# Hybrid attention block with top-k index masking and routed expert FFN

A Trainium2 kernel in Tile, and a series of changes to it. Each change is traced through the code, then its result is given.

The kernel normalises eight 128-row tiles of x, transposes them, and keeps the result `hT` as F32R high and low parts, so that each index or value projection is three matmul passes per 128-row chunk. Index scores select 256 keys per row through a threshold search and become additive masks; two groups of eight heads then run `score_steps` and `value_steps`, and `out_part` projects the result back. `ffn_tile` normalises again and stores rows to `h2d` and `x2d`; a router picks two experts per token, builds `tab`, and each expert gathers its rows from `h2d`. Most working tiles share tag `u` with 47 slots of 4 KiB, while PSUM has four one-bank slots of tag `p` and two two-bank slots of tag `m`. Data dependencies on tiles order the engines, and `mm` additionally keeps matmuls in program order.

## The inputs

The reference program's inputs, by name, type and shape:

~~~text
x: float32 [1, 1024, 1024]
c: float32 [1, 1024]
w_ada: float32 [1, 1024, 6144]
b_ada: float32 [1, 6144]
g_mix: float32 [1, 1024]
w_in: float32 [1, 1024, 2896]
b_forget: float32 [1, 8]
g_out_a: float32 [1, 512]
g_out_b: float32 [1, 512]
w_out: float32 [1, 1024, 1024]
g_ffn: float32 [1, 1024]
w_group: float32 [1, 1024, 4]
b_group: float32 [1, 4]
w_router: float32 [1, 4, 1024, 8]
b_router: float32 [1, 4, 8]
w_gate: float32 [1, 32, 1024, 256]
w_up: float32 [1, 32, 1024, 256]
w_down: float32 [1, 32, 256, 1024]
g_final: float32 [1024]
~~~

## The kernel

This version passes the check below. Parts that the changes do not touch are left out, as marked.

~~~python
from contextlib import ExitStack
import concourse.bass as bass
import concourse.tile as tile
from concourse import mybir
from concourse._compat import with_exitstack
from concourse.masks import make_identity
F32 = mybir.dt.float32
F32R = mybir.dt.float32r
BF = mybir.dt.bfloat16
I32 = mybir.dt.int32
U16 = mybir.dt.uint16
AF = mybir.ActivationFunctionType
OP = mybir.AluOpType
AX = mybir.AxisListType
D = 1024
L = 1024
NT = 8
NK = 8
WIN = 2896
C_AQ, C_AK, C_AV, C_IQ, C_IK, C_IW, C_BQ, C_BK, C_BV, C_BF = (
    0, 512, 640, 768, 1280, 1344, 1352, 1864, 2376, 2888)
TOPK = 256
EPS = 1e-6
NEG = -3e38
BIG = float(2 ** 127)
NE = 32
FF = 256
FAR = 4096
def dap(t, off, ap):
    return bass.AP(tensor=t.tensor, offset=t.offset + off, ap=ap)
@with_exitstack
def hymba_block(ctx: ExitStack, tc: tile.TileContext, x, c, w_ada, b_ada, g_mix, w_in, b_forget,
# ... lines 33 to 35 left out
    V, S, G, T, Q = nc.vector, nc.scalar, nc.gpsimd, nc.tensor, nc.sync
    dbg = dbg or {}
    const = ctx.enter_context(tc.tile_pool(name="const", bufs=1))
    upool = ctx.enter_context(tc.tile_pool(name="u", bufs=1))
    small = ctx.enter_context(tc.tile_pool(name="small", bufs=1))
    psum = ctx.enter_context(tc.tile_pool(name="psum", bufs=1, space=bass.MemoryType.PSUM))
    dram = ctx.enter_context(tc.tile_pool(name="dram", bufs=1, space=bass.MemoryType.DRAM))
    NU = 47
    def u(name, dt=F32, shape=(128, 1024)):
        return upool.tile(list(shape), dt, name=name, tag="u", bufs=NU)
    def after(i, dep):
        tc.add_manual_dep(i.ins, dep.ins.name, mybir.DependencyInfo(
# ... lines 48 to 51 left out
    def paced(i):
        return after(i, at["pace"]) if "pace" in at else i
    def mm(*a, **k):
        i = tc.keep_in_program_order(T.matmul(*a, **k))
        at["pe"] = i
        return i
# ... lines 58 to 61 left out
    def half(name, dt=F32, shape=(128, 512)):
        return small.tile(list(shape), dt, name=name, tag="half", bufs=3)
    def ps1(name, shape=(128, 512), dt=F32):
        return psum.tile(list(shape), dt, name=name, tag="p", bufs=4)
    def ps2(name, shape=(128, 1024), dt=F32):
        return psum.tile(list(shape), dt, name=name, tag="m", bufs=2)
    def sm(name, shape, dt=F32, bufs=2):
        return small.tile(list(shape), dt, name=name, tag=name, bufs=bufs)
    def dump(name, ap):
        if name in dbg:
            Q.dma_start(dbg[name], ap)
    xt = [u(f"x{i}") for i in range(NT)]
    def load_x(i):
        Q.dma_start(xt[i], dap(x, i * 128 * D, [[D, 128], [1, D]]))
    for i in range(6):
        load_x(i)
    ct = const.tile([128, 8], F32, name="ct")
    G.dma_start(ct, dap(c, 0, [[8, 128], [1, 8]]))
    vt = const.tile([32, 128], F32, name="vt")
# ... lines 81 to 85 left out
    bfg = const.tile([128, 1], F32, name="bfg")
    G.dma_start(bfg[96:104], dap(b_forget, 0, [[1, 8], [1, 1]]))
    bt = half("bt", shape=(16, 128))
    G.dma_start(bt, dap(b_ada, 0, [[128, 16], [1, 128]]))
    identf = const.tile([128, 128], F32, name="identf")
    make_identity(nc, identf)
    identb = const.tile([128, 128], BF, name="identb")
    V.tensor_copy(identb, identf)
    ones = const.tile([128, 128], F32, name="ones")
    V.memset(ones, 1.0)
    diag = const.tile([128, 128], BF, name="diag")
    V.memset(diag, 0.0)
    G.affine_select(diag, diag, pattern=[[-1, 128]], compare_op=OP.is_ge, fill=-BIG, base=0,
                    channel_multiplier=1)
    diagT = const.tile([128, 128], BF, name="diagT")
    V.memset(diagT, 0.0)
    G.affine_select(diagT, diagT, pattern=[[1, 128]], compare_op=OP.is_ge, fill=-BIG, base=0,
                    channel_multiplier=-1)
    def rsqrt(dst, ssq, n, inv):
        v = sm("rs_v", [128, 8])
        a = sm("rs_a", [128, 8])
        b = sm("rs_b", [128, 8], I32)
        y = sm("rs_y", [128, 8])
        v, a, b, y = v[:, :n], a[:, :n], b[:, :n], y[:, :n]
        V.tensor_scalar(v, ssq, inv, EPS, op0=OP.mult, op1=OP.add)
        V.tensor_scalar(b, v.bitcast(I32), 1, None, op0=OP.logical_shift_right)
        V.tensor_scalar(y.bitcast(I32), b, -1.0, float(0x5f3759df), op0=OP.mult, op1=OP.add)
        for k in range(3):
            V.tensor_tensor(a, v, y, op=OP.mult)
            V.scalar_tensor_tensor(a, a, -0.5, y, op0=OP.mult, op1=OP.mult)
            V.scalar_tensor_tensor(dst if k == 2 else y, a, 1.5, y, op0=OP.add, op1=OP.mult)
    def ada_add(acc, w, j):
        if j == 0:
            return V.tensor_scalar(acc, w, cs[:, 0:1], None, op0=OP.mult)
        return V.scalar_tensor_tensor(acc, w, cs[:, j:j + 1], acc, op0=OP.mult, op1=OP.add)
    def ada_load(sec, rows=range(8)):
        ws = []
        for j in rows:
            w = u("wada")
            Q.dma_start(w, dap(w_ada, j * 6144 + sec * 1024, [[8 * 6144, 128], [1, 1024]]))
            ws.append(w)
        return ws
    def split(raw, name, shape=(128, 1024), eng=None, pin=False):
        hi = u(name + "h", F32R, shape)
        lo = u(name + "l", F32R, shape)
        two = S.activation(hi, raw, AF.Copy), (eng or V).tensor_sub(lo, raw, hi.bitcast(F32))
        if pin:
            for i in two:
                ko(i)
        return hi, lo
    A = const.tile([128, 8], F32, name="A")
    Sh = const.tile([128, 8], F32, name="Sh")
# ... lines 138 to 153 left out
    def squares(i):
        ko(S.activation(ps2("junk"), xt[i], AF.Square, accum_out=ssq[:, i:i + 1]))
    def scaled(i):
        ko(S.activation(xt[i], xt[i], AF.Copy, scale=rs[:, i:i + 1]))
    def turned(hf):
        for k in range(NK):
            p = ps1("ph")
            for i in range(4):
                tr(p[:, i * 128:(i + 1) * 128], xt[hf * 4 + i][:, k * 128:(k + 1) * 128], identf)
            ko(S.activation(xT[k][:, hf * 512:(hf + 1) * 512], p, AF.Copy))
    def column(p, sec, k):
        return mm(p[:, k:k + 1], acc[sec][:, k * 128:(k + 1) * 128], ones[:, 0:1], start=True, stop=True)
    cs = const.tile([128, 8], F32, name="cs")
# ... lines 167 to 170 left out
    for i in range(4):
        squares(i)
    rsqrt(rs[:, 0:4], ssq[:, 0:4], 4, 1.0 / D)
    for i in range(4):
        squares(i + 4)
        if i < 2:
            scaled(i)
    gcol = const.tile([128, 24], F32, name="gcol")
    pv = ps1("pv")
    tr(pv[:, 0:24], vt[0:24], identf[0:24, 0:24])
    V.tensor_copy(gcol, pv[:, 0:24])
    bcol = const.tile([128, 16], F32, name="bcol")
    tr(pv[:, 24:40], bt, identf[0:16, 0:16])
    V.tensor_copy(bcol, pv[:, 24:40])
    V.tensor_scalar(bcol[:, 8:16], bcol[:, 8:16], 1.0, None, op0=OP.add)
    for i in range(2, 4):
        scaled(i)
    turned(0)
    for j in range(8):
        ko(ada_add(acc[1], ada[1][j], j))
        if j == 1:
            rsqrt(rs[:, 4:8], ssq[:, 4:8], 4, 1.0 / D)
    for i in range(4, NT):
        scaled(i)
    turned(1)
    p = ps2("pcol")
    for k in range(NK):
        column(p, 1, k)
    for j in range(8):
        for q in range(4 if j == 7 else 1):
            sl = slice(q * 256, (q + 1) * 256) if j == 7 else slice(0, 1024)
            ko(ada_add(acc[0][:, sl], ada[0][j][:, sl], j))
        if j == 5:
# ... lines 204 to 206 left out
    for k in range(NK):
        column(pcols[k > 1], 0, k)
    hT = {0: [], 1: []}
    def shift(k):
        if k < NK:
            ko(V.tensor_tensor(Sh[:, k:k + 1], pcols[k > 1][:, k:k + 1], bcol[:, k:k + 1], op=OP.add))
    def parts(raw, name, shape):
        hi, lo = u(name + "h", F32R, shape), u(name + "l", F32R, shape)
        ko(S.activation(hi, raw, AF.Copy))
# ... lines 216 to 220 left out
    for k in range(NK):
        hi, lo, t = u(f"hh{k}", F32R), u(f"hl{k}", F32R), u("ht")
        if k % 2:
            ko(S.activation(t, xT[k], AF.Identity, scale=A[:, k:k + 1], bias=Sh[:, k:k + 1]))
        else:
            ko(V.tensor_scalar(t, xT[k], A[:, k:k + 1], Sh[:, k:k + 1], op0=OP.mult, op1=OP.add))
        ko(S.activation(hi, xT[k], AF.Identity, scale=A[:, k:k + 1], bias=Sh[:, k:k + 1]))
        shift(k + 2)
        ko(V.tensor_tensor(lo, t, hi.bitcast(F32), op=OP.subtract))
        hT[0].append(hi)
        hT[1].append(lo)
        if k == 0:
            g1s = parts(g1, "g1", (128, 8, 128))
        if k in (1, 3):
            wiqs.append(parts(wiqr[k // 2], "wiq", (128, 4, 256)))
    dump("hT0", hT[0][0].bitcast(F32))
    dump("hL0", hT[1][0].bitcast(F32))
    PASSES = ((0, 0), (0, 1), (1, 0))
    def load_w(name, runs, pin=False):
        res = []
        for j in range(2):
            raw = u(name + "r", shape=(128, 4, 256))
            o = 0
            for c0, n in runs:
                Q.dma_start(raw[:, :, o:o + n],
                            dap(w_in, j * 512 * WIN + c0, [[WIN, 128], [128 * WIN, 4], [1, n]]))
                o += n
            res.append(split(raw, name, (128, 4, 256), G, pin))
        return lambda k, part, sl: res[k // 4][part][:, k % 4, sl]
    def proj_T(w, n0, n):
        p = ps1("pp")
        i = 0
        for k in range(NK):
            for a, b in PASSES:
                at["mm"] = T.matmul(p[:, :n], w(k, a), hT[b][k][:, n0:n0 + n], start=(i == 0), stop=(i == 23))
                i += 1
        return p
    K1 = u("K1", F32R)
    K2 = [u("K2e", F32R), u("K2o", F32R)]
    G.memset(K2[0][64:128].bitcast(F32), 0.0)
    G.memset(K2[1][0:64].bitcast(F32), 0.0)
    tz = u("tz")
    pk = [ps1("pp"), ps1("pp")]
    pq = [ps2("pq"), ps2("pq")]
    def chunk(k):
        for hf in range(2):
            for a, b in PASSES:
                at["mm"] = mm(pk[hf], g1s[a][:, k, :], hT[b][k][:, hf * 512:(hf + 1) * 512],
                              start=(k == 0 and a == b), stop=(k == NK - 1 and a == 1))
    def chunk_q(k, m):
        for n0, n in ((256, 256), (512, 512)):
            for a, b in PASSES:
                at["mm"] = mm(pq[m][:, n0:n0 + n], wiqs[k // 4][a][:, k % 4, m * 128:(m + 1) * 128],
                              hT[b][k][:, n0:n0 + n], start=(k == 0 and a == b), stop=(k == NK - 1 and a == 1))
    for k in range(NK):
        chunk(k)
        if k > 1:
            chunk_q(k - 2, 0)
            chunk_q(k - 2, 1)
    for m in range(2):
        for k in (6, 7):
            chunk_q(k, m)
    for hf in range(2):
        sl = slice(hf * 512, (hf + 1) * 512)
        p = pk[hf]
        S.activation(K1[0:64, sl], p[0:64], AF.Copy)
        S.activation(K1[64:128, sl], p[0:64], AF.Copy)
        V.tensor_sub(K2[0][0:64, sl], p[0:64], K1[0:64, sl].bitcast(F32))
        V.tensor_sub(K2[1][64:128, sl], p[0:64], K1[0:64, sl].bitcast(F32))
        S.activation(tz[64:128, sl], p[64:128], AF.Copy)
    score, key = {}, {}
    def halves(i):
        return score[i].bitcast(U16).rearrange("p (w t) -> p w t", t=2)
    k76, k543 = u("k76", BF, (128, 2048)), u("k543", BF, (128, 2048))
    for i, t, o in ((7, k76, 0), (6, k76, 1024), (5, k543, 0), (4, k543, 768), (3, k543, 1408),
                    (2, half("k2", BF, (128, 1024)), 0)):
        key[i] = t[:, o:o + (i + 1) * 128]
    def index_group(g, w=None):
        Q1 = {}
        for m in range(2):
            e, o = g * 4 + m * 2, g * 4 + m * 2 + 1
            Q1[e] = u("Q1e", F32R)
            Q1[o] = u("Q1o", F32R)
            for n0, n in ((256, 256), (512, 512)):
                sl = slice(n0, n0 + n)
                p = proj_T(lambda k, a: w(k, a, slice(m * 128, (m + 1) * 128)), n0, n) if w else pq[m][:, sl]
                S.activation(Q1[e][0:64, sl], p[0:64, :n], AF.Copy)
                S.activation(Q1[o][64:128, sl], p[64:128, :n], AF.Copy)
                V.tensor_sub(Q1[e][64:128, sl], p[0:64, :n], Q1[e][0:64, sl].bitcast(F32))
                V.tensor_sub(Q1[o][0:64, sl], p[64:128, :n], Q1[o][64:128, sl].bitcast(F32))
        return Q1
    def index_scores(Q1, i):
        w_ = (i + 1) * 128
        if i not in score:
            if i == 2:
                both = u("score24")
                score[2], score[4] = both[:, 0:384], both[:, 384:1024]
            else:
                score[i] = u(f"score{i}", shape=(128, w_))
        for h in sorted(Q1):
            p = ps2("pidx")
            for n0 in range(0, w_, 512):
                n = min(512, w_ - n0)
                T.matmul(p[:, n0:n0 + n], Q1[h][:, i * 128:(i + 1) * 128], K1[:, n0:n0 + n],
                         start=True, stop=False)
                T.matmul(p[:, n0:n0 + n], Q1[h][:, i * 128:(i + 1) * 128], K2[h % 2][:, n0:n0 + n],
                         start=False, stop=True)
            r = u("relu", shape=(128, w_))
# ... lines 329 to 341 left out
    iw = const.tile([128, 64], F32, name="iw")
# ... lines 343 to 347 left out
    VG = [(C_AV, 128), (C_BV, 128)], [(C_BV + 128, 384)]
    def vtile(j, mark=None):
        t = u(f"VT{j}", shape=(128, 5, 192))
        m = G.memset(t[:, :, 64:128], 1.0)
        if mark is not None:
            after(m, mark)
        return t
    def vblock(j, t):
        b = j * NT + t
        return VT[b // 5][:, b % 5]
    def v_load(g):
        parts = []
        ng = sum(n for _, n in VG[g])
        kk = 1024 // ng
        for k0 in range(0, NK, kk):
            raw = u("wvr", shape=(128, kk, ng))
            o = 0
            for c0, n in VG[g]:
                Q.dma_start(raw[:, :, o:o + n], dap(w_in, k0 * 128 * WIN + c0, [[WIN, 128], [128 * WIN, kk], [1, n]]))
                o += n
            parts.append(split(raw, "wv", (128, kk, ng), G, True))
        return kk, ng, parts
    def v_tile(g, wv, t, hook=None):
        kk, ng, parts = wv
        p = ps1("pvv")
        i = 0
        for k in range(NK):
            for a, b in PASSES:
                at["mm"] = T.matmul(p[:, :ng], hT[a][k][:, t * 128:(t + 1) * 128], parts[k // kk][b][:, k % kk, :],
                                    start=(i == 0), stop=(i == 23))
                i += 1
        if hook:
            hook()
        for z in range(ng // 128):
            S.activation(vblock(2 * g + z, t).rearrange("p (h d) -> p h d", d=64)[:, 0:3:2],
                         p[:, z * 128:(z + 1) * 128].rearrange("p (h d) -> p h d", d=64), AF.Copy)
    VT = [vtile(j) for j in range(4)]
    w1 = load_w("wiq", [(C_IQ + 256, 256)])
    wv0 = v_load(0)
    WV1 = 4
    Q1b = None
    todo = list(range(NT))
    for i in range(2, NT):
        index_scores(Q1, i)
        if i == 3:
            Q1b = index_group(1, w1)
        if i > 3 and todo:
            v_tile(0, wv0, todo.pop(0))
    for i in range(2, NT):
# ... lines 397 to 401 left out
    mjunk = const.tile([128, 1024], BF, name="mjunk")
    HIGH = -65536
    GROUPS = (6, 7), (2, 3, 4, 5)
    class Search:
        def __init__(self, tiles, signs):
            self.tiles, self.signs = tiles, signs
            n, z = len(tiles), tiles[0]
            self.cnt, self.need, self.low, self.a, self.b, self.lf = (
                const.tile([128, n], F32, name=f"{nm}{z}") for nm in ("cnt", "need", "low", "sga", "sgb", "lwf"))
            self.bits, self.top, self.g, self.li = (
                const.tile([128, n], I32, name=f"{nm}{z}") for nm in ("bits", "top", "flip", "lwi"))
            self.flag = const.tile([128, n], F32, name=f"flag{z}")
# ... lines 414 to 419 left out
        def tally(self, i, src, thr, op=OP.is_ge):
            paced(V.tensor_scalar(mjunk[:, :(i + 1) * 128], src, thr, None, op0=op, op1=OP.add,
                                  accum_out=self.col(self.cnt, i)))
        def sign(self, i, src, scale):
            paced(S.activation(sjunk[:, :(i + 1) * 128], src, AF.Sign, bias=self.col(self.low, i), scale=scale,
                               accum_out=self.col(self.cnt, i)))
# ... lines 426 to 506 left out
    def fthr(i):
        return next(f.col(f.bits.bitcast(F32), i) for f in finds if i in f.tiles)
    def search_steps():
        X, Y = finds
# ... lines 511 to 536 left out
    def load_b(z):
        return load_w("wb", [((C_BK if z % 2 else C_BQ) + z // 2 * 256, 256)])
    def load_aq(g):
        return load_w("waq", [(C_AQ + g * 128 + m * 64 + z * 256, 64) for m in range(2) for z in range(2)])
# ... lines 541 to 548 left out
    CU = u("CU", F32R)
    if True:
        R = slice(96, 104)
# ... lines 552 to 563 left out
    def proj_pair(w, cols, name, scale, beside=None):
        d = dram.tile([2, 128, L], F32, name=name)
# ... lines 566 to 580 left out
    QB, KB, QA = [None] * 4, [None] * 4, [None] * 4
    PT = [2] * 8 + [2] * 8 + [2] * 8
# ... lines 583 to 589 left out
    def mask_row(i):
        w_ = (i + 1) * 128
        thr = fthr(i)
        st = {}
        def above():
            st["ge"] = ge = u("ge", BF, (128, 2, 1024))
            st["gt"], st["eq"], st["need"] = ge[:, 0, :w_], ge[:, 1, :w_], sm("need", [128, 1])
            paced(V.tensor_scalar(st["gt"], score[i], thr, None, op0=OP.is_gt, op1=OP.add, accum_out=st["need"]))
        def equal():
            paced(V.tensor_scalar(st["eq"], score[i], thr, None, op0=OP.is_equal))
            V.tensor_scalar(st["need"], st["need"], -1.0, float(TOPK), op0=OP.mult, op1=OP.add)
        def scan():
            st["pc"] = u("pc", shape=(128, w_))
            paced(V.tensor_tensor_scan(st["pc"], ones[:, 0:1].to_broadcast([128, w_]), st["eq"], 0.0, op0=OP.mult, op1=OP.add))
        def first():
            paced(V.scalar_tensor_tensor(st["eq"], st["pc"], st["need"], st["eq"], op0=OP.is_le, op1=OP.mult))
        def both():
            paced(V.scalar_tensor_tensor(st["gt"], st["gt"], -1.0, st["eq"], op0=OP.add, op1=OP.add))
        def big():
            if i // 2 not in mt:
                mt[i // 2] = u("madd", BF, (128, 2, 1024))
            madd[i] = mt[i // 2][:, i % 2, :w_]
            paced(V.tensor_scalar(madd[i], st["gt"], BIG, None, op0=OP.mult))
            dump(f"madd{i}", madd[i])
        return [above, equal, scan, first, both, big]
    def mask_col(kb):
        i0 = max(kb, 2)
        if kb % 2 == 0:
            mt[0] = u("maskT", BF, (128, 2, 1024))
        maskT[kb] = mt[0][:, kb % 2]
        p = ps1("pmt", (128, 1024), BF)
        for i in range(i0, NT):
            tr(p[:, i * 128:(i + 1) * 128], madd[i][:, kb * 128:(kb + 1) * 128], identb)
        S.activation(maskT[kb][:, i0 * 128:], p[:, i0 * 128:], AF.Copy)
        if kb < 2:
            paced(G.memset(maskT[kb][:, 0:256], 0.0))
            G.tensor_copy(maskT[kb][:, kb * 128:(kb + 1) * 128], diagT)
    MAIN = (slice(0, 64), slice(64, 128))
    OTHER = (slice(64, 128), slice(0, 64))
    E0 = (64, 0)
    qx, qy, kx, ky = [], [], [], []
    def operand_tiles(par):
        for lst, nm in ((qx, "qx"), (kx, "kx"), (qy, "qy"), (ky, "ky")):
            lst.append(u(f"{nm}{par}", F32R))
        for tl, n in ((qx[par], 2), (kx[par], 5)):
            paced(G.memset(tl[OTHER[par]].bitcast(F32), 0.0))
            G.memset(tl[E0[par]:E0[par] + n].bitcast(F32), 1.0)
    def cp(dst, src, q=None):
        (q or Q).dma_start(dst.bitcast(F32), src.bitcast(F32))
    def fill_q(par, d):
# ... lines 640 to 642 left out
    def fill_k(par, d):
        cp(kx[par][MAIN[par]], d[0, MAIN[par]])
# ... lines 645 to 680 left out
    def score_steps(n, P):
        par, masked = n % 2, n >= 8
        tl = {}
        def block(hf, kb):
            q0 = max(kb * 128, hf * 512)
            m = (hf + 1) * 512 - q0
            p = ps1("pst")
            free = not masked and q0 != kb * 128
            mm(p[:, :m], kx[par][:, kb * 128:(kb + 1) * 128], qx[par][:, q0:q0 + m], start=True, stop=False)
            mm(p[:, :m], ky[par][:, kb * 128:(kb + 1) * 128], qy[par][:, q0:q0 + m], start=False, stop=free)
            if masked:
                mm(p[:, :m], identb, maskT[kb][:, q0:q0 + m], start=False, stop=True)
            elif not free:
                mm(p[:, :128], identb, diagT, start=False, stop=True)
            if hf == 0:
                slot = (0, 0), (0, 512), (1, 0), (0, 896)
            else:
                slot = (0, 0), (0, 512), (1, 0), (1, 512), (2, 0), (2, 512), (3, 0), (2, 896)
            i, off = slot[kb]
            if (hf, i) not in tl:
                tl[hf, i] = u("P")
            P[hf, kb] = tl[hf, i][:, off:off + m], q0
            S.activation(P[hf, kb][0], p[:, :m], AF.Exp)
        return [((hf + 1) * 512 - max(kb * 128, hf * 512), lambda hf=hf, kb=kb: block(hf, kb))
                for hf in range(2) for kb in range(4 * hf + 4)]
    O = {}
    DEN = {}
    def otile(g, hf, z):
        return O[g, hf, z // 2][:, z % 2]
    def value_steps(n, P):
        j, par = (n % 8) // 2, n % 2
        g, blk, h = (1, 1 + j, 2 * j + par) if n < 8 else (0, 0, j + 4 * par)
        z, row = h // 2, MAIN[h % 2]
        cols = slice(0, 128) if par == 0 else slice(64, 192)
        po = {}
        def step(hf, kb):
            if kb == 0:
                po[hf] = ps1("po")
                if (g, hf, z // 2) not in O:
                    O[g, hf, z // 2] = u(f"O{g}{hf}", shape=(128, 2, 512))
                if (g, z) not in DEN:
                    DEN[g, z] = u("den")
            pt, q0 = P[hf, kb]
            mm(po[hf][:, q0 - hf * 512:], vblock(blk, kb)[:, cols], pt, start=(kb == 0), stop=(kb == 4 * hf + 3))
            if kb == 4 * hf + 3:
                S.activation(DEN[g, z][row, hf * 512:(hf + 1) * 512], po[hf][OTHER[par]], AF.Copy)
                S.activation(otile(g, hf, z)[row], po[hf][MAIN[par]], AF.Copy)
        return [((hf + 1) * 512 - max(kb * 128, hf * 512), lambda hf=hf, kb=kb: step(hf, kb))
                for hf in range(2) for kb in range(4 * hf + 4)]
    def normalise(g, z):
        den = DEN[g, z]
        st = {}
        def guess():
            st["r"] = r = u("rden")
            paced(S.activation(r, den, AF.Ln))
            S.activation(r, r, AF.Exp, scale=-1.0)
        def one():
            paced(V.tensor_tensor(den, den, st["r"], op=OP.mult))
        def two():
            paced(V.scalar_tensor_tensor(st["r"], den, 2.0, st["r"], op0=OP.subtract, op1=OP.mult))
        def times(hf):
            o = otile(g, hf, z)
            paced(V.scalar_tensor_tensor(o, o, -1.0, st["r"][:, hf * 512:(hf + 1) * 512], op0=OP.mult, op1=OP.mult))
        return [guess, one, two, lambda: times(0), lambda: times(1)]
    ro = const.tile([128, 2, 8], F32, name="ro")
    OH = {}
    ssq4 = const.tile([128, 2, 4, 8], F32, name="ssq4")
# ... lines 748 to 829 left out
    wr = const.tile([128, 8, 36], F32, name="wr")
    br = const.tile([128, 36], F32, name="br")
# ... lines 832 to 845 left out
    MW = (0, 0.95)
    ROWS = {4: (7, 2), 5: (6, 3), 6: (5, 4)}
    def side(n):
        def spread(steps, lo, hi):
            return [(lo + (hi - lo) * (k + 0.5) / len(steps), f) for k, f in enumerate(steps)]
        r = []
        if n < 4:
            r += spread([lambda: tick(1, at["pe"])] * (3, 3, 3, 3)[n], 0, 0.9)
        if n == min(ROWS):
            for _ in steps:
                pass
        if n in ROWS:
            r += spread([f for i in ROWS[n] for f in mask_row(i)], *MW)
        if n == 5:
            r.append((0.3, positions))
        if n == 7:
            r += spread([lambda k=k: mask_col(k) for k in range(8)], 0.1, 1)
        if n in (8, 10, 12, 14):
            sec, nm = {8: (2, "gm"), 10: (3, "sf"), 12: (4, "af"), 14: (5, "gf")}[n]
            adds, fin = ada_steps(sec, nm)
            r += spread(adds, 0, 0.95)
            held["fin"] = fin
        if n in (9, 11, 13, 15):
            r.append((0.35, held.pop("fin")))
        if n in (10, 11):
            for z in (0, 1) if n == 10 else (2, 3):
                sq, su = norm_steps(1, z, held.get("sq"))
                held["sq"] = sq.sq
                r.append((0.1 + 0.4 * (z % 2), sq))
                if z == 3:
                    held.pop("sq")
                    held["su"] = su
        if n == 12:
            r += [(0.1, held.pop("su")), (0.2, lambda: group_norm(1))]
        if n == 13:
            r += spread([lambda hf=hf, jj=jj: group_split(1, hf, jj) for hf in range(2) for jj in range(2)], 0, 0.9)
# ... lines 882 to 895 left out
    def ada_steps(sec, name):
# ... lines 897 to 905 left out
        def finish():
# ... lines 907 to 912 left out
            if name in ("sf", "af"):
# ... lines 914 to 916 left out
                col = const.tile([128, 8], F32, name=name + "c")
# ... lines 918 to 924 left out
    KA = proj_pair(lambda k, a, sl: g2s[a][:, k, sl], slice(0, 128), "KA", 1.0)
# ... lines 926 to 946 left out
    if True:
        PP = {}
        norm = []
        NW = (0.2, 0.66, 0.73, 0.8, 0.87)
# ... lines 951 to 978 left out
    h2d = dram.tile([L, D], F32, name="h2d")
    x2d = dram.tile([L, D], F32, name="x2d")
    lg4 = const.tile([128, NT, 4], F32, name="lg4")
    lg32 = const.tile([128, NT, 32], F32, name="lg32")
    x2 = []
    def out_part(i, g, mid=None):
# ... lines 985 to 990 left out
        for hf in range(2):
# ... lines 992 to 994 left out
            for z in range(4):
                hl = OH[g, th, z // 2]
                for a, b in PASSES:
                    at["out", i] = mm(p, hl[a][:, z % 2, io:io + 128], wo[g, z][b][:, sl], start=(n == 0), stop=(n == 11))
                    n += 1
            if mid and not hf:
                mid()
            if both is None:
                V.scalar_tensor_tensor(xi[:, sl], p, ro[:, g, i:i + 1], xi[:, sl], op0=OP.mult, op1=OP.add)
        if both is not None:
            V.scalar_tensor_tensor(xi, both, ro[:, g, i:i + 1], xi, op0=OP.mult, op1=OP.add)
        at["pace"] = at["pe"]
    fixed = {}
    def fix(name, dt=F32R, shape=(128, 1024)):
        if name not in fixed:
            fixed[name] = u(name, dt, shape)
        return fixed[name]
    r2s = const.tile([128, NT], F32, name="r2s")
    HT = {}
    H2V = ()
    def ffn_tile(i):
        xi = x2[i]
        h2t, h2p, sq = fix(f"h2t{i % 2}", F32), fix(f"y{i % 2}", F32, (128, 8, 128)), sm("sq1", [128, 1])
        S.activation(h2p, xi.rearrange("q (k p) -> q k p", k=8), AF.Square, accum_out=sq)
        G.tensor_mul(h2t, xi, af)
        rsqrt(r2s[:, i:i + 1], sq, 1, 1.0 / D)
        a, b = (t.rearrange("q (p k) -> q p k", k=8) for t in (h2t, sf))
        h2q = h2p.rearrange("q k p -> q p k")
        if i in H2V:
            V.scalar_tensor_tensor(h2q, a, r2s[:, i:i + 1], b, op0=OP.mult, op1=OP.add)
        else:
            S.activation(h2t, h2t, AF.Copy, scale=r2s[:, i:i + 1])
            G.tensor_tensor(h2q, a, b, op=OP.add)
        def put():
            Q.dma_start(h2d[i * 128:(i + 1) * 128], h2p.rearrange("q k p -> q (k p)"))
            Q.dma_start(x2d[i * 128:(i + 1) * 128], xi)
        return put
    def turn(i):
        p = ps2("ph2")
        for k in range(NK):
            tr(p[:, k * 128:(k + 1) * 128], x2[i][:, k * 128:(k + 1) * 128], identf)
        HT[i] = fix(f"xg{i % 2}", F32)
        S.activation(HT[i], p, AF.Copy)
    def logits(i):
        xT = HT[i]
        p = ps1("plg")
        for k in range(NK):
            mm(p[:, 0:36], xT[:, k * 128:(k + 1) * 128], wr[:, k], start=(k == 0), stop=(k == NK - 1))
        V.scalar_tensor_tensor(lg4[:, i], p[:, 0:4], r2s[:, i:i + 1], br[:, 0:4], op0=OP.mult, op1=OP.add)
        V.scalar_tensor_tensor(lg32[:, i], p[:, 4:36], r2s[:, i:i + 1], br[:, 4:36], op0=OP.mult, op1=OP.add)
    def const_iota(name, pattern, cm, base=0):
        n = 1
        for _, k in pattern:
            n *= k
        ti = half("ioi", I32, (128, n))
        G.iota(ti, pattern=pattern, base=base, channel_multiplier=cm)
        tf = const.tile([128, n], F32, name=name)
# ... lines 1052 to 1059 left out
    ent = const.tile([128, NT, 2, 4], I32, name="ent")
# ... lines 1061 to 1063 left out
    val = const.tile([128, NT, 2, 2], F32, name="val")
    V.tensor_scalar(val[:, :, :, 0], ent[:, :, :, 0], float(-FAR), None, op0=OP.add)
    places = const_iota("places", [[1, 128]], 0)
    ohs = const.tile([128, NT, 32], BF, name="ohs")
    slot = const.tile([128, NT, 2], I32, name="slot")
    tabf = const.tile([128, NE], F32, name="tabf")
    tab = const.tile([128, NE], I32, name="tab")
    def bc(ap, n):
        return ap[:, :, None].to_broadcast([128, ap.shape[1], n])
    oh = mjunk.bitcast(F32).rearrange("p (t c e) -> p t c e", t=NT, c=2)
    gb = const.tile([128, NT], F32, name="gb")
    m12 = const.tile([128, NT, 2], F32, name="m12")
    pos = const.tile([128, NT, 2], F32, name="pos")
    def select(i):
        r, b, em = sm("r", [128, 32], bufs=4), sm("rb", [128, 1], bufs=4), sm("em", [128, 32], bufs=4)
        def first(src, k, best):
            yield V.scalar_tensor_tensor(r[:, 0:k], src, best, down[:, 32 - k:], op0=OP.is_equal, op1=OP.mult)
            yield V.tensor_reduce(b, r[:, 0:k], AX.X, OP.max)
        g, m1, m2 = gb[:, i:i + 1], m12[:, i, 0:1], m12[:, i, 1:2]
        def values():
            yield V.tensor_reduce(g, lg4[:, i], AX.X, OP.max)
            yield from first(lg4[:, i], 4, g)
            yield V.tensor_scalar(r[:, 0:4], r[:, 0:4], b, -1e30, op0=OP.is_lt, op1=OP.mult)
            yield V.tensor_tensor(em.rearrange("p (g e) -> p g e", g=4), lg32[:, i].rearrange("p (g e) -> p g e", g=4),
                                  r[:, 0:4, None].to_broadcast([128, 4, 8]), op=OP.add)
            yield V.tensor_reduce(m1, em, AX.X, OP.max)
            yield from first(em, 32, m1)
            yield V.tensor_scalar(oh[:, i, 0], r, b, None, op0=OP.is_equal)
            yield V.scalar_tensor_tensor(em, oh[:, i, 0], -2e30, em, op0=OP.mult, op1=OP.add)
            yield V.tensor_reduce(m2, em, AX.X, OP.max)
        def second():
            yield from first(em, 32, m2)
            yield V.scalar_tensor_tensor(ohs[:, i], r, b, oh[:, i, 0], op0=OP.is_equal, op1=OP.add)
            yield V.tensor_scalar(oh[:, i, 1], r, b, None, op0=OP.is_equal)
        return values(), second()
    def selects(i0, n):
        s = slice(i0, i0 + n)
        two, b = half("rem", shape=(128, 2, 4, 32)), sm("bn", [128, n], bufs=1)
        r, em = two[:, 0, :n], two[:, 1, :n]
        def first(r, src, k, best):
            yield V.tensor_tensor(r, src, bc(best, k), op=OP.is_equal)
            yield V.tensor_tensor(r, r, down[:, None, 32 - k:].to_broadcast([128, n, k]), op=OP.mult)
            yield V.tensor_reduce(b, r, AX.X, OP.max)
        g, m1, m2 = gb[:, s], m12[:, s, 0], m12[:, s, 1]
        r4 = sm("r4", [128, n, 4], bufs=1)
        yield V.tensor_reduce(g, lg4[:, s], AX.X, OP.max)
        yield from first(r4, lg4[:, s], 4, g)
        yield V.tensor_tensor(r4, r4, bc(b, 4), op=OP.is_lt)
        e8, l8, r8 = em.rearrange("p n (g e) -> p (n g) e", e=8), lg32[:, s].rearrange("p n (g e) -> p (n g) e", e=8), \
            r4.rearrange("p n g -> p (n g)")
        yield V.scalar_tensor_tensor(e8, bc(r8, 8), -1e30, l8, op0=OP.mult, op1=OP.add)
        yield V.tensor_reduce(m1, em, AX.X, OP.max)
        yield from first(r, em, 32, m1)
        yield V.tensor_tensor(oh[:, s, 0], r, bc(b, 32), op=OP.is_equal)
        yield V.scalar_tensor_tensor(em, oh[:, s, 0], -2e30, em, op0=OP.mult, op1=OP.add)
        yield V.tensor_reduce(m2, em, AX.X, OP.max)
        yield from first(r, em, 32, m2)
        yield V.tensor_tensor(oh[:, s, 1], r, bc(b, 32), op=OP.is_equal)
        yield V.tensor_tensor(ohs[:, s], oh[:, s, 0], oh[:, s, 1], op=OP.add)
    def weigh(i0, n, B):
        s = slice(i0, i0 + n)
        ge, pg = sm("ge", [128, n, 4], bufs=1), sm("pg", [128, n], bufs=1)
        d, e1 = sm("dm", [128, n], bufs=1), sm("e1", [128, n], bufs=1)
        def group():
            yield V.tensor_tensor(ge, lg4[:, s], bc(gb[:, s], 4), op=OP.subtract)
            yield S.activation(ge, ge, AF.Exp)
            yield None
            yield V.tensor_reduce(pg, ge, AX.X, OP.add)
            yield V.reciprocal(pg, pg)
        def pair():
            yield V.tensor_tensor(d, m12[:, s, 1], m12[:, s, 0], op=OP.subtract)
            yield S.activation(d, d, AF.Exp)
            yield None
            yield V.tensor_scalar(e1, d, 1.0, None, op0=OP.add)
            yield V.reciprocal(e1, e1)
            yield V.tensor_tensor(val[:, s, 0, 1], e1, pg, op=OP.mult)
            yield V.tensor_tensor(val[:, s, 1, 1], val[:, s, 0, 1], d, op=OP.mult)
            for c_ in range(2):
                yield V.tensor_tensor(B[:, :, c_], oh[:, s, c_][:, :, :, None].to_broadcast([128, n, 32, 2]),
                                      val[:, s, c_][:, :, None, :].to_broadcast([128, n, 32, 2]), op=OP.mult)
        return group(), pair()
    def count_pairs(i0, n):
        p = ps1("pcnt", (128, n, 32))
        for i in range(i0, i0 + n):
            mm(p[:, i - i0], tri, ohs[:, i], start=True, stop=(i == 0))
            for j in range(i):
                mm(p[:, i - i0], onesb, ohs[:, j], start=False, stop=(j == i - 1))
        return p
    def place(i0, n, p, A):
        todo = [(i, c_) for i in range(n) for c_ in range(2)]
        for i, c_ in todo:
            yield V.tensor_tensor_reduce(sm("q", [128, 32]), oh[:, i0 + i, c_], p[:, i], 1.0, 0.0, OP.mult, OP.add,
                                         accum_out=pos[:, i0 + i, c_:c_ + 1])
        for i, c_ in todo:
            yield V.tensor_scalar(A[:, i, c_], places, pos[:, i0 + i, c_:c_ + 1], None, op0=OP.is_equal)
    def tables(n):
        if n > 1:
            a, b = (fix(f"raw{RING - k}", F32) for k in (2, 1))
        else:
            t = half("AB")
            a, b = t[:, 0:256], t[:, 256:384]
        return (a[:, 0:n * 256].rearrange("p (n c q) -> p n c q", n=n, c=2),
                b[:, 0:n * 128].rearrange("p (n c e v) -> p n c e v", n=n, c=2, v=2))
    def run(*gens, pin=False):
        gens = list(gens)
        while gens:
            for g in list(gens):
                try:
                    i = next(g)
                except StopIteration:
                    gens.remove(g)
                    continue
                if pin and i is not None:
                    ko(i)
    def behind(k, gen):
        for _ in range(k):
            yield None
        yield from gen
    def enter(i0, A, B, tiles):
        if i0 + tiles[0] == 0:
            at["tab"] = ps1("ptab", (128, NE, 2))
        for i in tiles:
            for c_ in range(2):
                mm(at["tab"], A[:, i, c_], B[:, i, c_], start=(i0 + i + c_ == 0), stop=(i0 + i + c_ == NT))
        if i0 + tiles[-1] == NT - 1:
            V.tensor_scalar(tab, at["tab"][:, :, 0], float(FAR), None, op0=OP.add)
            V.tensor_copy(tabf, at["tab"][:, :, 1])
# ... lines 1191 to 1197 left out
    RING = 29
# ... lines 1199 to 1203 left out
    LOADS = {-5: 4, -1: 6, 2: 4, 3: 6, 4: 0, 5: 0, 6: 4}
    def load_tiles(n, mark):
        for _ in range(n):
            k, (e, j) = next(tiles, (0, (NE, 0)))
            if e == NE:
                return
            t = fix(f"raw{k % RING}", F32)
            if j < 4:
                src = dap((w_gate, w_up)[j % 2], e * D * FF + j // 2 * 4 * FF, [[8 * FF, 128], [1, 4 * FF]])
            else:
                src = dap(w_down, e * D * FF + (j - 4) * D, [[2 * D, 128], [1, D]])
            after(Q.dma_start(t, src), mark)
            raw[e][j] = t
# ... lines 1217 to 1237 left out
    for i in range(NT):
        out_part(i, 0, (lambda: turn(i - 1)) if i else None)
        puts.append(ffn_tile(i))
        if i < LATER:
            puts.pop(0)()
        load_tiles(LOADS.get(i, 0), at["out", i])
        if i:
            logits(i - 1)
        if i == 7:
            turn(7)
        if i in (4, 6):
            run(selects(*{4: (0, 4), 6: (4, 2)}[i]))
        if i in (5, 7):
            i0, n = {5: (0, 4), 7: (4, 2)}[i]
            A, B = tables(n)
            p = count_pairs(i0, n)
            run(place(i0, n, p, A))
            run(*weigh(i0, n, B))
        if i == 6:
            enter(0, A, B, (0, 1, 2, 3))
    load_tiles(LAST[0], at["out", 7])
    for f in puts:
        f()
    load_tiles(RING - 2 - LAST[0] - sum(LOADS.values()), at["out", 7])
    first6, then6 = select(6)
    run(first6, pin=True)
    run(then6, pin=True)
    logits(7)
    p = count_pairs(6, 1)
    enter(4, A, B, (0, 1))
    load_tiles(LAST[1], at["out", 7])
    A1, B1 = tables(1)
    A2, B2 = tables(1)
    first7, then7 = select(7)
    group6, pair6 = weigh(6, 1, B1)
    run(first7, behind(1, group6), behind(2, pair6), behind(4, place(6, 1, p, A1)), pin=True)
    enter(6, A1, B1, (0,))
    group7, pair7 = weigh(7, 1, B2)
    run(then7, pair7, group7, pin=True)
    p = count_pairs(7, 1)
    run(place(7, 1, p, A2), pin=True)
    enter(7, A2, B2, (0,))
    xgs = [fix("xg0"), fix("xg1")]
    for t in xgs:
        G.memset(t, 0.0)
    XG, XS, AS, GU, DN, AV, PG, PY = [{} for _ in range(8)]
    def gather(e):
        XG[e] = xgs[e % 2]
        return ko(G.indirect_dma_start(out=XG[e], out_offset=None, in_=h2d,
                                       in_offset=bass.IndirectOffsetOnAxis(ap=tab[:, e:e + 1], axis=0),
                                       bounds_check=L - 1, oob_is_err=False))
    def refill(n):
        load_tiles(n, at["gu"])
    def both(hi, lo, w):
        ko(S.activation(hi, w, AF.Copy))
        ko(V.tensor_tensor(lo, w, hi.bitcast(F32), op=OP.subtract))
    def split_gu(e, j):
        GU[e] = [[fix(f"wgu{k}{n}", F32R, (128, 2, 2, 256)) for n in "hl"] for k in range(4)]
        w = raw[e][j].rearrange("p (k f c) -> p k f c", k=2, f=2)
        for k in range(2):
            hi, lo = GU[e][j // 2 * 2 + k]
            both(hi[:, j % 2], lo[:, j % 2], w[:, k])
    def split_dn(e):
        hi, lo = fix("wd0h"), fix("wd0l")
        both(hi, lo, raw[e][4])
        DN[e] = hi, lo, raw[e][5]
# ... lines 1304 to 1390 left out
    mxi = const.tile([128, 1], I32, name="mxi")
    tot = const.tile([128, NE], F32, name="tot")
    def totals():
        mxf = const.tile([128, 1], F32, name="mxf")
# ... lines 1395 to 1402 left out
    EARLY = 4
    sqf, vf, yf, nf = (const.tile([128, NT], F32, name=n) for n in ("sqf", "vf", "yf", "nf"))
# ... lines 1405 to 1430 left out
    POOL = (0, 2, 4)
# ... lines 1432 to 1518 left out
    NO = 2 * L // 128 - 1
    most = nc.values_load(mxi[0:1, 0:1], min_val=0, max_val=L)
    with tc.If(most > 128):
        tab2d = dram.tile([NO * 128, 4], I32, name="tab2d")
# ... lines 1523 to 1629 left out
_INS = ['x', 'c', 'w_ada', 'b_ada', 'g_mix', 'w_in', 'b_forget', 'g_out_a', 'g_out_b', 'w_out', 'g_ffn',
        'w_group', 'b_group', 'w_router', 'b_router', 'w_gate', 'w_up', 'w_down', 'g_final']
_OUTS = [((1, 1024, 1024), 'float32')]
def kernel(**inputs):
# ... lines 1634 to 1640 left out
    for name in _INS:
        a = _np.ascontiguousarray(inputs[name])
        arrays[f"in_{name}_dram"] = a
        args.append(nc.dram_tensor(f"in_{name}_dram", a.shape, _mybir.dt.from_np(a.dtype), kind="ExternalInput").ap())
    for i, (shape, dtype) in enumerate(_OUTS):
        dt = _mybir.dt.from_np(_np.dtype(dtype))
        args.append(nc.dram_tensor(f"out_{i}_dram", shape, dt, kind="ExternalOutput").ap())
# ... lines 1648 to 1653 left out
~~~

## The check

Each version is built for the chip and then run in the instruction-level simulator with its race detector on. The run must end, and the outputs must be finite and agree with the reference within bounds. A version can fail by a data race (a PSUM bank conflict among them), a semaphore race, a deadlock, NaN or inf, wrong values, a read of memory that it has not written, or a refusal by the build. The simulator fills memory that was never written with NaN and refuses most reads of bytes that still belong to an earlier tile. Tile gives a tile its slot at its first write; tiles of one tag take their slots in the order in which the code first writes them, while other ready work may be reordered; a deadlock over slots is found when the kernel is built.

## Change 1, to the kernel above

~~~diff
--- before.py
+++ after.py
@@ -101,19 +101,19 @@
     V.memset(diagT, 0.0)
     G.affine_select(diagT, diagT, pattern=[[1, 128]], compare_op=OP.is_ge, fill=-BIG, base=0,
                     channel_multiplier=-1)
-    def rsqrt(dst, ssq, n, inv):
+    def rsqrt(dst, ssq, n, inv, pin=lambda i: i):
         v = sm("rs_v", [128, 8])
         a = sm("rs_a", [128, 8])
         b = sm("rs_b", [128, 8], I32)
         y = sm("rs_y", [128, 8])
         v, a, b, y = v[:, :n], a[:, :n], b[:, :n], y[:, :n]
-        V.tensor_scalar(v, ssq, inv, EPS, op0=OP.mult, op1=OP.add)
-        V.tensor_scalar(b, v.bitcast(I32), 1, None, op0=OP.logical_shift_right)
-        V.tensor_scalar(y.bitcast(I32), b, -1.0, float(0x5f3759df), op0=OP.mult, op1=OP.add)
+        pin(V.tensor_scalar(v, ssq, inv, EPS, op0=OP.mult, op1=OP.add))
+        pin(V.tensor_scalar(b, v.bitcast(I32), 1, None, op0=OP.logical_shift_right))
+        pin(V.tensor_scalar(y.bitcast(I32), b, -1.0, float(0x5f3759df), op0=OP.mult, op1=OP.add))
         for k in range(3):
-            V.tensor_tensor(a, v, y, op=OP.mult)
-            V.scalar_tensor_tensor(a, a, -0.5, y, op0=OP.mult, op1=OP.mult)
-            V.scalar_tensor_tensor(dst if k == 2 else y, a, 1.5, y, op0=OP.add, op1=OP.mult)
+            pin(V.tensor_tensor(a, v, y, op=OP.mult))
+            pin(V.scalar_tensor_tensor(a, a, -0.5, y, op0=OP.mult, op1=OP.mult))
+            pin(V.scalar_tensor_tensor(dst if k == 2 else y, a, 1.5, y, op0=OP.add, op1=OP.mult))
     def ada_add(acc, w, j):
         if j == 0:
             return V.tensor_scalar(acc, w, cs[:, 0:1], None, op0=OP.mult)
@@ -188,8 +188,8 @@
     turned(0)
     for j in range(8):
         ko(ada_add(acc[1], ada[1][j], j))
-        if j == 1:
-            rsqrt(rs[:, 4:8], ssq[:, 4:8], 4, 1.0 / D)
+        if j == 3:
+            rsqrt(rs[:, 4:8], ssq[:, 4:8], 4, 1.0 / D, ko)
     for i in range(4, NT):
         scaled(i)
     turned(1)
@@ -236,7 +236,7 @@
     dump("hT0", hT[0][0].bitcast(F32))
     dump("hL0", hT[1][0].bitcast(F32))
     PASSES = ((0, 0), (0, 1), (1, 0))
-    def load_w(name, runs, pin=False):
+    def load_w(name, runs, pin=False, eng=None):
         res = []
         for j in range(2):
             raw = u(name + "r", shape=(128, 4, 256))
@@ -245,16 +245,17 @@
                 Q.dma_start(raw[:, :, o:o + n],
                             dap(w_in, j * 512 * WIN + c0, [[WIN, 128], [128 * WIN, 4], [1, n]]))
                 o += n
-            res.append(split(raw, name, (128, 4, 256), G, pin))
+            res.append(split(raw, name, (128, 4, 256), eng or G, pin))
         return lambda k, part, sl: res[k // 4][part][:, k % 4, sl]
-    def proj_T(w, n0, n):
+    def proj_T(w, n0, n, op=None):
         p = ps1("pp")
         i = 0
         for k in range(NK):
             for a, b in PASSES:
-                at["mm"] = T.matmul(p[:, :n], w(k, a), hT[b][k][:, n0:n0 + n], start=(i == 0), stop=(i == 23))
+                at["mm"] = (op or T.matmul)(p[:, :n], w(k, a), hT[b][k][:, n0:n0 + n], start=(i == 0), stop=(i == 23))
                 i += 1
         return p
+    w1 = load_w("wiq", [(C_IQ + 256, 256)], True, V)
     K1 = u("K1", F32R)
     K2 = [u("K2e", F32R), u("K2o", F32R)]
     G.memset(K2[0][64:128].bitcast(F32), 0.0)
@@ -280,6 +281,8 @@
     for m in range(2):
         for k in (6, 7):
             chunk_q(k, m)
+    pq2 = [[proj_T(lambda k, a: w1(k, a, slice(m * 128, (m + 1) * 128)), n0, n, mm)
+            for n0, n in ((256, 256), (512, 512))] for m in range(1)]
     for hf in range(2):
         sl = slice(hf * 512, (hf + 1) * 512)
         p = pk[hf]
@@ -303,7 +306,12 @@
             Q1[o] = u("Q1o", F32R)
             for n0, n in ((256, 256), (512, 512)):
                 sl = slice(n0, n0 + n)
-                p = proj_T(lambda k, a: w(k, a, slice(m * 128, (m + 1) * 128)), n0, n) if w else pq[m][:, sl]
+                if not w:
+                    p = pq[m][:, sl]
+                elif m == 0:
+                    p = pq2[0][n0 // 512]
+                else:
+                    p = proj_T(lambda k, a: w(k, a, slice(m * 128, (m + 1) * 128)), n0, n)
                 S.activation(Q1[e][0:64, sl], p[0:64, :n], AF.Copy)
                 S.activation(Q1[o][64:128, sl], p[64:128, :n], AF.Copy)
                 V.tensor_sub(Q1[e][64:128, sl], p[0:64, :n], Q1[e][0:64, sl].bitcast(F32))
@@ -382,7 +390,6 @@
             S.activation(vblock(2 * g + z, t).rearrange("p (h d) -> p h d", d=64)[:, 0:3:2],
                          p[:, z * 128:(z + 1) * 128].rearrange("p (h d) -> p h d", d=64), AF.Copy)
     VT = [vtile(j) for j in range(4)]
-    w1 = load_w("wiq", [(C_IQ + 256, 256)])
     wv0 = v_load(0)
     WV1 = 4
     Q1b = None
~~~

The change loads and splits `w1` before the index projections, pinning the split's subtraction to the Vector engine, computes the second group's `m == 0` projections early into `pq2`, and pins and delays one `rsqrt`. Two things are to be checked: whether the four `ps1` slots suffice while `pk` and `pq2` are live, and whether the earlier `wiq` tiles find `u` slots without a cycle against the pinned order.

Each `ps1` tile here is 128 by 512 F32, one bank, and tag `p` has `bufs=4`. `pk = [ps1("pp"), ps1("pp")]` takes two slots. `for m in range(1)` makes two calls of `proj_T`, which take the other two; `pq` is in tag `m`. The next readers, the `for hf in range(2)` copies, read no PSUM tile but `pk`, so two slots come back while `pq2` waits for `index_group(1, w1)`. There `pq2[0][n0 // 512]` gives entry 0 for 256 and entry 1 for 512, and the `m == 1` calls use returned slots.

`load_w` writes two raws, two highs and two lows, six of `NU = 47` slots. Printed tiles written before it and read after it are sixteen in `hT`, two in `g1s` and four in `wiqs`: 22. The `xT` and `ht` tiles have their last printed readers in the loop above.

The pinned Copy and subtraction of `w1` come after the pinned writes of `hT` and read only their own raw tile and high part, so they wait for no later matmul and no cycle forms. `rsqrt` at `j == 3` still precedes `scaled(4)`.

Verdict: it passes the check.

Result: the version passed the check.

## Change 2, on top of change 1

~~~diff
--- before.py
+++ after.py
@@ -1018,24 +1018,45 @@
         return fixed[name]
     r2s = const.tile([128, NT], F32, name="r2s")
     HT = {}
-    H2V = ()
+    epsc = const.tile([128, 1], F32, name="epsc")
+    V.memset(epsc, EPS)
+    def root(dst, sq):
+        y, v, a = (sm(f"rs_{k}", [128, 8])[:, 0:1] for k in "yva")
+        ko(S.activation(y, sq, AF.Ln, bias=epsc, scale=1.0 / D))
+        ko(S.activation(y, y, AF.Exp, scale=-0.5))
+        V.tensor_scalar(v, sq, 1.0 / D, EPS, op0=OP.mult, op1=OP.add)
+        V.tensor_tensor(a, v, y, op=OP.mult)
+        V.scalar_tensor_tensor(a, a, -0.5, y, op0=OP.mult, op1=OP.mult)
+        V.scalar_tensor_tensor(dst, a, 1.5, y, op0=OP.add, op1=OP.mult)
     def ffn_tile(i):
         xi = x2[i]
         h2t, h2p, sq = fix(f"h2t{i % 2}", F32), fix(f"y{i % 2}", F32, (128, 8, 128)), sm("sq1", [128, 1])
-        S.activation(h2p, xi.rearrange("q (k p) -> q k p", k=8), AF.Square, accum_out=sq)
-        G.tensor_mul(h2t, xi, af)
-        rsqrt(r2s[:, i:i + 1], sq, 1, 1.0 / D)
+        ko(S.activation(h2p, xi.rearrange("q (k p) -> q k p", k=8), AF.Square, accum_out=sq))
+        if i < NT - 1:
+            G.tensor_mul(h2t, xi, af)
+        else:
+            V.tensor_mul(h2t, xi, af)
+        root(r2s[:, i:i + 1], sq)
         a, b = (t.rearrange("q (p k) -> q p k", k=8) for t in (h2t, sf))
         h2q = h2p.rearrange("q k p -> q p k")
-        if i in H2V:
-            V.scalar_tensor_tensor(h2q, a, r2s[:, i:i + 1], b, op0=OP.mult, op1=OP.add)
-        else:
+        if i < NT - 1:
             S.activation(h2t, h2t, AF.Copy, scale=r2s[:, i:i + 1])
             G.tensor_tensor(h2q, a, b, op=OP.add)
         def put():
             Q.dma_start(h2d[i * 128:(i + 1) * 128], h2p.rearrange("q k p -> q (k p)"))
             Q.dma_start(x2d[i * 128:(i + 1) * 128], xi)
         return put
+    def last_h2():
+        i = NT - 1
+        dg, p = half("dg", shape=(128, 128)), ps2("ph27")
+        S.activation(dg, identf, AF.Copy, scale=r2s[:, i:i + 1])
+        h2q = fix(f"y{i % 2}").rearrange("q k p -> q p k")
+        for hf in range(2):
+            sl = slice(hf * 512, (hf + 1) * 512)
+            mm(p[:, sl], dg, fix(f"h2t{i % 2}")[:, sl], start=True, stop=False)
+            mm(p[:, sl], identf, sf[:, sl], start=False, stop=True)
+            S.activation(h2q[:, hf * 64:(hf + 1) * 64], p[:, sl].rearrange("q (p k) -> q p k", k=8), AF.Copy)
+            yield
     def turn(i):
         p = ps2("ph2")
         for k in range(NK):
@@ -1248,23 +1269,21 @@
         if i < LATER:
             puts.pop(0)()
         load_tiles(LOADS.get(i, 0), at["out", i])
+        if i in (5, 7):
+            i0, n = {5: (0, 4), 7: (4, 2)}[i]
+            A, B = tables(n)
+            p = count_pairs(i0, n)
+            run(place(i0, n, p, A))
+            run(*weigh(i0, n, B))
         if i:
             logits(i - 1)
         if i == 7:
             turn(7)
         if i in (4, 6):
             run(selects(*{4: (0, 4), 6: (4, 2)}[i]))
-        if i in (5, 7):
-            i0, n = {5: (0, 4), 7: (4, 2)}[i]
-            A, B = tables(n)
-            p = count_pairs(i0, n)
-            run(place(i0, n, p, A))
-            run(*weigh(i0, n, B))
         if i == 6:
             enter(0, A, B, (0, 1, 2, 3))
     load_tiles(LAST[0], at["out", 7])
-    for f in puts:
-        f()
     load_tiles(RING - 2 - LAST[0] - sum(LOADS.values()), at["out", 7])
     first6, then6 = select(6)
     run(first6, pin=True)
~~~

The change replaces `rsqrt` in `ffn_tile` with `root`, treats the last tile separately, defines `last_h2`, moves the `(5, 7)` block ahead of `logits` and removes the loop over `puts`. Two things are to be checked: whether `root` gives an accurate `r2s` from its Ln and Exp seed, and whether every row of `h2d` and `x2d` is stored with its final value before it is read.

`root` forms y = exp(-0.5 ln(sq/1024 + EPS)) on the Scalar engine, then v = sq/1024 + EPS and dst = (1.5 - 0.5 v y y) y on the Vector engine. That is one Newton step: a seed off by a relative 1e-4 leaves about 1.5e-8. `epsc` is set by `V.memset(epsc, EPS)`. `r2s` is accurate.

`put` holds the only printed DMAs into `h2d` and `x2d`. The tile loop appends one closure per `i` and calls `puts.pop(0)()` only under `if i < LATER:`, so the closures from tile `LATER` on stay in the list. In the version it starts from, `for f in puts:` called them. That loop is removed, and `last_h2` is defined but never called.

Rows from `LATER * 128` to 1023 are therefore never stored. Each token has two chosen experts, so the gathers with `in_=h2d` name these rows, and `bounds_check=L - 1` admits them. They read unwritten memory, which the simulator fills with NaN. A second fault, that `y1` keeps only tile 7's squares, stays hidden because tile 7's `put` is not called.

Verdict: it produces NaN or inf.

Result: the version produced NaN or inf.

~~~text
NonfiniteError: h2d_5578 has 14336 nan elements, 21.21212121212121% of the runs that the gather moves
~~~

## Change 3, on top of change 1

~~~diff
--- before.py
+++ after.py
@@ -1018,24 +1018,45 @@
         return fixed[name]
     r2s = const.tile([128, NT], F32, name="r2s")
     HT = {}
-    H2V = ()
+    epsc = const.tile([128, 1], F32, name="epsc")
+    V.memset(epsc, EPS)
+    def root(dst, sq):
+        y, v, a = (sm(f"rs_{k}", [128, 8])[:, 0:1] for k in "yva")
+        ko(S.activation(y, sq, AF.Ln, bias=epsc, scale=1.0 / D))
+        ko(S.activation(y, y, AF.Exp, scale=-0.5))
+        V.tensor_scalar(v, sq, 1.0 / D, EPS, op0=OP.mult, op1=OP.add)
+        V.tensor_tensor(a, v, y, op=OP.mult)
+        V.scalar_tensor_tensor(a, a, -0.5, y, op0=OP.mult, op1=OP.mult)
+        V.scalar_tensor_tensor(dst, a, 1.5, y, op0=OP.add, op1=OP.mult)
     def ffn_tile(i):
         xi = x2[i]
         h2t, h2p, sq = fix(f"h2t{i % 2}", F32), fix(f"y{i % 2}", F32, (128, 8, 128)), sm("sq1", [128, 1])
-        S.activation(h2p, xi.rearrange("q (k p) -> q k p", k=8), AF.Square, accum_out=sq)
-        G.tensor_mul(h2t, xi, af)
-        rsqrt(r2s[:, i:i + 1], sq, 1, 1.0 / D)
+        ko(S.activation(h2p, xi.rearrange("q (k p) -> q k p", k=8), AF.Square, accum_out=sq))
+        if i < NT - 1:
+            G.tensor_mul(h2t, xi, af)
+        else:
+            V.tensor_mul(h2t, xi, af)
+        root(r2s[:, i:i + 1], sq)
         a, b = (t.rearrange("q (p k) -> q p k", k=8) for t in (h2t, sf))
         h2q = h2p.rearrange("q k p -> q p k")
-        if i in H2V:
-            V.scalar_tensor_tensor(h2q, a, r2s[:, i:i + 1], b, op0=OP.mult, op1=OP.add)
-        else:
+        if i < NT - 1:
             S.activation(h2t, h2t, AF.Copy, scale=r2s[:, i:i + 1])
             G.tensor_tensor(h2q, a, b, op=OP.add)
         def put():
             Q.dma_start(h2d[i * 128:(i + 1) * 128], h2p.rearrange("q k p -> q (k p)"))
             Q.dma_start(x2d[i * 128:(i + 1) * 128], xi)
         return put
+    def last_h2():
+        i = NT - 1
+        dg, p = half("dg", shape=(128, 128)), ps2("ph27")
+        S.activation(dg, identf, AF.Copy, scale=r2s[:, i:i + 1])
+        h2q = fix(f"y{i % 2}").rearrange("q k p -> q p k")
+        for hf in range(2):
+            sl = slice(hf * 512, (hf + 1) * 512)
+            mm(p[:, sl], dg, fix(f"h2t{i % 2}")[:, sl], start=True, stop=False)
+            mm(p[:, sl], identf, sf[:, sl], start=False, stop=True)
+            S.activation(h2q[:, hf * 64:(hf + 1) * 64], p[:, sl].rearrange("q (p k) -> q p k", k=8), AF.Copy)
+            yield
     def turn(i):
         p = ps2("ph2")
         for k in range(NK):
@@ -1248,30 +1269,34 @@
         if i < LATER:
             puts.pop(0)()
         load_tiles(LOADS.get(i, 0), at["out", i])
+        if i in (5, 7):
+            i0, n = {5: (0, 4), 7: (4, 2)}[i]
+            A, B = tables(n)
+            p = count_pairs(i0, n)
+            run(place(i0, n, p, A))
+            run(*weigh(i0, n, B))
         if i:
             logits(i - 1)
         if i == 7:
             turn(7)
         if i in (4, 6):
             run(selects(*{4: (0, 4), 6: (4, 2)}[i]))
-        if i in (5, 7):
-            i0, n = {5: (0, 4), 7: (4, 2)}[i]
-            A, B = tables(n)
-            p = count_pairs(i0, n)
-            run(place(i0, n, p, A))
-            run(*weigh(i0, n, B))
         if i == 6:
             enter(0, A, B, (0, 1, 2, 3))
     load_tiles(LAST[0], at["out", 7])
-    for f in puts:
-        f()
     load_tiles(RING - 2 - LAST[0] - sum(LOADS.values()), at["out", 7])
     first6, then6 = select(6)
     run(first6, pin=True)
     run(then6, pin=True)
     logits(7)
+    parts = last_h2()
+    next(parts)
+    enter(4, A, B, (0, 1))
     p = count_pairs(6, 1)
-    enter(4, A, B, (0, 1))
+    for _ in parts:
+        pass
+    for f in puts:
+        f()
     load_tiles(LAST[1], at["out", 7])
     A1, B1 = tables(1)
     A2, B2 = tables(1)
@@ -1286,7 +1311,7 @@
     enter(7, A2, B2, (0,))
     xgs = [fix("xg0"), fix("xg1")]
     for t in xgs:
-        G.memset(t, 0.0)
+        S.activation(t, t, AF.Copy, scale=0.0)
     XG, XS, AS, GU, DN, AV, PG, PY = [{} for _ in range(8)]
     def gather(e):
         XG[e] = xgs[e % 2]
~~~

The change computes `r2s` with `root`, forms the last tile's h2 by matmul in `last_h2`, issues the remaining `puts` after it, and clears `xgs` by a Copy scaled by zero. Two things are to be checked: whether `y1` holds tile 7's complete h2, scaled once by `r2s`, when its put reads it, and whether `xg0` and `xg1` hold only written, finite values when cleared.

For `i == 7`, `ffn_tile` writes `h2t1` by `V.tensor_mul(h2t, xi, af)` and skips the Copy scaled by `r2s`, so `h2t1` carries no factor. `dg` is `identf` with row q times `r2s[q, 7]`; being diagonal it is its own transpose. The first `mm` gives `r2s` times `h2t1`, and the second, `start=False`, adds `sf`. Each half is 512 F32 columns, one bank. The Copies fill indices 0 to 63 and 64 to 127 of `h2q`, eight `k` each, all 1024 elements. `next(parts)` emits the first half, `for _ in parts:` the second, and `for f in puts:` follows, so the DMA depends on both writes. `root` ends in a Newton step, which squares its seed's error.

`turn(6)` writes `xg0` and `turn(7)` writes `xg1` with `S.activation(HT[i], p, AF.Copy)`, all 1024 columns, from transposes of finite `x2`. `fix` returns those same tiles by name. `logits(6)` and `logits(7)`, their readers, precede the clear, and a finite value times 0.0 is zero.

Verdict: it passes the check.

Result: the version passed the check.

## Change 4, on top of change 1

~~~diff
--- before.py
+++ after.py
@@ -1036,6 +1036,17 @@
             Q.dma_start(h2d[i * 128:(i + 1) * 128], h2p.rearrange("q k p -> q (k p)"))
             Q.dma_start(x2d[i * 128:(i + 1) * 128], xi)
         return put
+    def last_h2():
+        i = NT - 1
+        dg, p = half("dg", shape=(128, 128)), ps2("ph27")
+        S.activation(dg, identf, AF.Copy, scale=r2s[:, i:i + 1])
+        h2q = fix(f"y{i % 2}").rearrange("q k p -> q p k")
+        for hf in range(2):
+            sl = slice(hf * 512, (hf + 1) * 512)
+            mm(p[:, sl], dg, fix(f"h2t{i % 2}")[:, sl], start=True, stop=False)
+            mm(p[:, sl], identf, sf[:, sl], start=False, stop=True)
+            S.activation(h2q[:, hf * 64:(hf + 1) * 64], p[:, sl].rearrange("q (p k) -> q p k", k=8), AF.Copy)
+            yield
     def turn(i):
         p = ps2("ph2")
         for k in range(NK):
@@ -1248,30 +1259,34 @@
         if i < LATER:
             puts.pop(0)()
         load_tiles(LOADS.get(i, 0), at["out", i])
+        if i in (5, 7):
+            i0, n = {5: (0, 4), 7: (4, 2)}[i]
+            A, B = tables(n)
+            p = count_pairs(i0, n)
+            run(place(i0, n, p, A))
+            run(*weigh(i0, n, B))
         if i:
             logits(i - 1)
         if i == 7:
             turn(7)
         if i in (4, 6):
             run(selects(*{4: (0, 4), 6: (4, 2)}[i]))
-        if i in (5, 7):
-            i0, n = {5: (0, 4), 7: (4, 2)}[i]
-            A, B = tables(n)
-            p = count_pairs(i0, n)
-            run(place(i0, n, p, A))
-            run(*weigh(i0, n, B))
         if i == 6:
             enter(0, A, B, (0, 1, 2, 3))
     load_tiles(LAST[0], at["out", 7])
-    for f in puts:
-        f()
     load_tiles(RING - 2 - LAST[0] - sum(LOADS.values()), at["out", 7])
     first6, then6 = select(6)
     run(first6, pin=True)
     run(then6, pin=True)
     logits(7)
+    parts = last_h2()
+    next(parts)
+    enter(4, A, B, (0, 1))
     p = count_pairs(6, 1)
-    enter(4, A, B, (0, 1))
+    for _ in parts:
+        pass
+    for f in puts:
+        f()
     load_tiles(LAST[1], at["out", 7])
     A1, B1 = tables(1)
     A2, B2 = tables(1)
@@ -1286,7 +1301,7 @@
     enter(7, A2, B2, (0,))
     xgs = [fix("xg0"), fix("xg1")]
     for t in xgs:
-        G.memset(t, 0.0)
+        S.activation(t, t, AF.Copy, scale=0.0)
     XG, XS, AS, GU, DN, AV, PG, PY = [{} for _ in range(8)]
     def gather(e):
         XG[e] = xgs[e % 2]
~~~

The change adds a matmul form of the last tile's h2 in `last_h2`, moves the `(5, 7)` block and the remaining `puts`, and clears `xgs` by a Copy scaled by zero. Two things are to be checked: whether `xg0` and `xg1` hold only written, finite values when cleared, and whether the result `last_h2` writes to `y1` carries the factor `r2s[:, 7:8]` exactly once.

`HT[i] = fix(f"xg{i % 2}", F32)` makes `xg0` and `xg1` the tiles that `turn` fills. `turn(6)` and `turn(7)` are the last writers, each through `S.activation(HT[i], p, AF.Copy)` over all 1024 columns of transposed `x2`. `logits(6)` and `logits(7)` read them before the clear, and `fix("xg0")` returns the same tile. Finite values times 0.0 give zeros, so this place holds.

`ffn_tile` is unchanged here. With `H2V = ()`, tile 7 takes the `else` branch: `S.activation(h2t, h2t, AF.Copy, scale=r2s[:, i:i + 1])` scales `h2t1` in place, and the Pool add writes the finished h2 to `y1`. `last_h2` then builds `dg` as `identf` scaled by the same `r2s[:, 7:8]` and multiplies it by `h2t1`, which already carries the factor.

The Copies from `p` overwrite all of `y1` with `r2s` squared times `xi` times `af`, plus `sf`. `put` runs after this and stores it to rows 896 to 1023 of `h2d`. `x2` is an unnormalised residual, so nothing makes `r2s` one, and the experts compute those tokens from wrong inputs.

Verdict: it gives wrong values.

Result: the version gave wrong values.

~~~text
output 0 (1, 1024, 1024): relative error 2.695e-01 (under 2e-2 is asked for); farthest at (0, 939, 403): -16.458782196044922 for 21.702537536621094
~~~
